# Dense SwiGLU up-projection: both activation halves in one 512-column matmul over four PSUM banks from step 2, with the halves summed on the Scalar and Vector engines

A Trainium2 kernel in raw Bass, reviewed for correctness before it was run.

## The reference

~~~python
import jax, jax.numpy as jnp
from jax import lax
import numpy as np
D_MODEL = 1024
BATCH = 1
SEQ = 256
DEPTH = 2
N_A = DEPTH // 2
N_B = DEPTH - N_A
N_DENSE = (DEPTH + 1) // 2
N_MOE = DEPTH // 2
HEAD_DIM = 128
N_HEADS_A = D_MODEL // HEAD_DIM
N_KV_HEADS_A = 2
GROUP_A = N_HEADS_A // N_KV_HEADS_A
N_IDX_HEADS = 8
IDX_DIM = 64
MAX_TOPK = 256
N_HEADS_B = D_MODEL // HEAD_DIM
ROPE_THETA = 500000.0
ROT_FRAC = 4
Q_BLOCK = 128
NORM_EPS = 1e-6
D_FF = 2816
N_EXPERTS = 8
TOP_K_EXPERTS = 2
A_Q = N_HEADS_A * HEAD_DIM
A_K = N_KV_HEADS_A * HEAD_DIM
A_V = N_KV_HEADS_A * HEAD_DIM
A_QI = N_IDX_HEADS * IDX_DIM
A_KI = IDX_DIM
A_WI = N_IDX_HEADS
A_IN = A_Q + A_K + A_V + A_QI + A_KI + A_WI
A_SPLITS = (A_Q, A_Q + A_K, A_Q + A_K + A_V, A_Q + A_K + A_V + A_QI, A_Q + A_K + A_V + A_QI + A_KI)
KV_B = 2 * N_HEADS_B * HEAD_DIM
kernel_name = "yoco_dsa_stickbreaking_moe_block"
def rms_norm(x, w):
    xf = x.astype(jnp.float32)
    y = xf * lax.rsqrt(jnp.mean(xf * xf, axis=-1, keepdims=True) + NORM_EPS)
    return (y * w.astype(jnp.float32)).astype(x.dtype)
def partial_rope(x, pos):
    d = x.shape[-1]
    r = d // ROT_FRAC
    half = r // 2
    inv = ROPE_THETA ** (-jnp.arange(half, dtype=jnp.float32) * 2.0 / r)
    ang = pos.astype(jnp.float32)[:, None] * inv[None, :]
    shape = (1, pos.shape[0]) + (1,) * (x.ndim - 3) + (half,)
    cos = jnp.cos(ang).reshape(shape).astype(x.dtype)
    sin = jnp.sin(ang).reshape(shape).astype(x.dtype)
    x1, x2, rest = x[..., :half], x[..., half:r], x[..., r:]
    return jnp.concatenate([x1 * cos - x2 * sin, x2 * cos + x1 * sin, rest], axis=-1)
def swiglu(u, w_gate_up, w_down):
    g, up = jnp.split(u @ w_gate_up, 2, axis=-1)
    return (jax.nn.silu(g) * up) @ w_down
def dsa_attention(h, norm_w, w_in, q_norm_w, k_norm_w, w_out):
    B, S, _ = h.shape
    topk = min(MAX_TOPK, S // 4)
    pos = jnp.arange(S)
    u = rms_norm(h, norm_w)
    q, k, v, qi, ki, wi = jnp.split(u @ w_in, A_SPLITS, axis=-1)
    q = q.reshape(B, S, N_KV_HEADS_A, GROUP_A, HEAD_DIM)
    k = k.reshape(B, S, N_KV_HEADS_A, HEAD_DIM)
    v = v.reshape(B, S, N_KV_HEADS_A, HEAD_DIM)
    q = partial_rope(rms_norm(q, q_norm_w), pos)
    k = partial_rope(rms_norm(k, k_norm_w), pos)
    qi = partial_rope(qi.reshape(B, S, N_IDX_HEADS, IDX_DIM), pos)
    ki = partial_rope(ki[:, :, None, :], pos)[:, :, 0, :]
    wi = wi * (N_IDX_HEADS ** -0.5)
    s_idx = jnp.arange(S)
    scale = HEAD_DIM ** -0.5
    gather = jax.vmap(lambda kb, ib: kb[ib])
    def block(i):
        start = i * Q_BLOCK
        t = start + jnp.arange(Q_BLOCK)
        qb = lax.dynamic_slice_in_dim(q, start, Q_BLOCK, axis=1)
        qib = lax.dynamic_slice_in_dim(qi, start, Q_BLOCK, axis=1)
        wib = lax.dynamic_slice_in_dim(wi, start, Q_BLOCK, axis=1)
        causal = s_idx[None, :] <= t[:, None]
        rel = jax.nn.relu(jnp.einsum('bqhd,bsd->bqhs', qib, ki).astype(jnp.float32) * (IDX_DIM ** -0.5))
        score = jnp.einsum('bqhs,bqh->bqs', rel, wib.astype(jnp.float32))
        score = jnp.where(causal[None], score, -jnp.inf)
        _, sel = lax.top_k(score, topk)
        sel_valid = sel <= t[None, :, None]
        k_sel = gather(k, sel)
        v_sel = gather(v, sel)
        logits = jnp.einsum('bqhgd,bqkhd->bqhgk', qb, k_sel).astype(jnp.float32) * scale
        logits = jnp.where(sel_valid[:, :, None, None, :], logits, -jnp.inf)
        p = jax.nn.softmax(logits, axis=-1).astype(v.dtype)
        o = jnp.einsum('bqhgk,bqkhd->bqhgd', p, v_sel)
        return o.reshape(B, Q_BLOCK, A_Q)
    o = lax.map(block, jnp.arange(S // Q_BLOCK))
    o = jnp.transpose(o, (1, 0, 2, 3)).reshape(B, S, A_Q)
    return o @ w_out
def stick_breaking_attention(h, norm_w, w_q, w_out, k_sb, v_sb):
    B, S, _ = h.shape
    u = rms_norm(h, norm_w)
    q = (u @ w_q).reshape(B, S, N_HEADS_B, HEAD_DIM)
    s_idx = jnp.arange(S)
    scale = HEAD_DIM ** -0.5
    def block(i):
        start = i * Q_BLOCK
        t = start + jnp.arange(Q_BLOCK)
        qb = lax.dynamic_slice_in_dim(q, start, Q_BLOCK, axis=1)
        strict = (s_idx[None, :] < t[:, None])[None, None]
        z = jnp.einsum('bqhd,bshd->bhqs', qb, k_sb).astype(jnp.float32) * scale
        log_beta = jax.nn.log_sigmoid(z)
        log_keep = jnp.where(strict, jax.nn.log_sigmoid(-z), 0.0)
        after = lax.cumsum(log_keep, axis=3, reverse=True) - log_keep
        a = jnp.where(strict, jnp.exp(log_beta + after), 0.0)
        o = jnp.einsum('bhqs,bshd->bqhd', a.astype(v_sb.dtype), v_sb)
        return o.reshape(B, Q_BLOCK, N_HEADS_B * HEAD_DIM)
    o = lax.map(block, jnp.arange(S // Q_BLOCK))
    o = jnp.transpose(o, (1, 0, 2, 3)).reshape(B, S, N_HEADS_B * HEAD_DIM)
    return o @ w_out
def moe_ffn(u, router_w, w_gate_up, w_down):
    B, S, D = u.shape
    tok = u.reshape(B * S, D)
    logits = (tok @ router_w).astype(jnp.float32)
    top_vals, top_idx = lax.top_k(logits, TOP_K_EXPERTS)
    gates = jax.nn.softmax(top_vals, axis=-1)
    dense_gates = jnp.sum(jax.nn.one_hot(top_idx, N_EXPERTS, dtype=jnp.float32) * gates[..., None], axis=1)
    y = jnp.zeros_like(tok)
    for e in range(N_EXPERTS):
        y = y + dense_gates[:, e:e + 1].astype(tok.dtype) * swiglu(tok, w_gate_up[e], w_down[e])
    return y.reshape(B, S, D)
def setup_inputs(seed: int = 0) -> dict:
    key = jax.random.key(seed)
    ks = iter(jax.random.split(key, 32))
    def w(shape, fan_in):
        return jax.random.normal(next(ks), shape, jnp.float32) * (fan_in ** -0.5)
    def gain(shape):
        return 1.0 + 0.02 * jax.random.normal(next(ks), shape, jnp.float32)
    return {
        "x": jax.random.normal(next(ks), (BATCH, SEQ, D_MODEL), jnp.float32),
        "a_norm_w": gain((N_A, D_MODEL)),
        "a_w_in": w((N_A, D_MODEL, A_IN), D_MODEL),
        "a_q_norm_w": gain((N_A, HEAD_DIM)),
        "a_k_norm_w": gain((N_A, HEAD_DIM)),
        "a_w_out": w((N_A, A_Q, D_MODEL), A_Q),
        "kv_norm_w": gain((D_MODEL,)),
        "kv_w": w((D_MODEL, KV_B), D_MODEL),
        "b_norm_w": gain((N_B, D_MODEL)),
        "b_w_q": w((N_B, D_MODEL, N_HEADS_B * HEAD_DIM), D_MODEL),
        "b_w_out": w((N_B, N_HEADS_B * HEAD_DIM, D_MODEL), N_HEADS_B * HEAD_DIM),
        "ffn_norm_w": gain((DEPTH, D_MODEL)),
        "dense_w_gate_up": w((N_DENSE, D_MODEL, 2 * D_FF), D_MODEL),
        "dense_w_down": w((N_DENSE, D_FF, D_MODEL), D_FF),
        "moe_router_w": w((N_MOE, D_MODEL, N_EXPERTS), D_MODEL),
        "moe_w_gate_up": w((N_MOE, N_EXPERTS, D_MODEL, 2 * D_FF), D_MODEL),
        "moe_w_down": w((N_MOE, N_EXPERTS, D_FF, D_MODEL), D_FF),
    }
def reference(x, a_norm_w, a_w_in, a_q_norm_w, a_k_norm_w, a_w_out, kv_norm_w, kv_w,
              b_norm_w, b_w_q, b_w_out, ffn_norm_w, dense_w_gate_up, dense_w_down,
              moe_router_w, moe_w_gate_up, moe_w_down):
    B, S, _ = x.shape
    h = x
    k_sb = v_sb = None
    for l in range(DEPTH):
        if l < N_A:
            h = h + dsa_attention(h, a_norm_w[l], a_w_in[l], a_q_norm_w[l], a_k_norm_w[l], a_w_out[l])
        else:
            j = l - N_A
            h = h + stick_breaking_attention(h, b_norm_w[j], b_w_q[j], b_w_out[j], k_sb, v_sb)
        u = rms_norm(h, ffn_norm_w[l])
        if l % 2 == 0:
            h = h + swiglu(u, dense_w_gate_up[l // 2], dense_w_down[l // 2])
        else:
            m = l // 2
            h = h + moe_ffn(u, moe_router_w[m], moe_w_gate_up[m], moe_w_down[m])
        if l == N_A - 1:
            kv = rms_norm(h, kv_norm_w) @ kv_w
            k_sb, v_sb = jnp.split(kv, 2, axis=-1)
            k_sb = k_sb.reshape(B, S, N_HEADS_B, HEAD_DIM)
            v_sb = v_sb.reshape(B, S, N_HEADS_B, HEAD_DIM)
    return h
_drawn_inputs = setup_inputs
def setup_inputs(seed=0):
    import zlib
    import numpy as np
    out = dict(_drawn_inputs(seed))
    spreads = {}
    factors = {'a_q_norm_w': 3.475, 'a_k_norm_w': 3.697, 'kv_norm_w': 2.736, 'b_norm_w': 3.362}
    for name, (base, spread) in spreads.items():
        noise = np.random.default_rng([zlib.crc32(name.encode()), seed]).standard_normal(out[name].shape)
        drawn = base * np.exp(spread * noise) if base else spread * noise
        out[name] = __import__('jax').numpy.asarray(drawn.astype(out[name].dtype))
    for name, factor in factors.items():
        out[name] = (out[name] * factor).astype(out[name].dtype)
    return out
~~~

## The kernel before

This version passed the check below.

Parts that the change does not touch are left out, as marked.

~~~python
import concourse.bass as bass
from concourse import mybir
from concourse.alu_op_type import AluOpType as ALU
from contextlib import ExitStack
P = 128
TOK = 256
NT = TOK // P
DM = 1024
KD = DM // P
HD = 128
NH = 8
NKV = 2
GROUP = NH // NKV
IH, ID = 8, 64
A_IN = 2120
C_K, C_V, C_QI, C_KI, C_WI = 1024, 1280, 1536, 2048, 2112
TOPK = 64
F = 2816
FSTEP = 256
STEPS = F // FSTEP
NEXP = 8
SLOTS = 96
CHUNKS = -(-TOK // SLOTS)
JOBS = NEXP * CHUNKS
RING = 4
EPS = 1e-6
SCALE = HD ** -0.5
NOT_CAUSAL = -1.0e38
TAKEN = -2.0e38
MASKED = -1.0e30
STRICT_BOUND = 2.0 ** 100
NO_SLOT = -1.0e4
K_ID, K_BEFORE, K_UPTO, K_ONES, K_IMASK, K_SLOT, K_COS, K_SIN = 0, 128, 256, 384, 512, 768, 864, 896
K_EPS, K_ROW, K_TOKEN = 928, 929, 945
K_HD_EPS = 947
K_SUM = 948
K_END = 956
NORM_A, NORM_F0, NORM_F1, NORM_KV, NORM_B = range(5)
T_IN, T_OUT, T_DENSE = 0, 5, 7
T_BQ, T_BK, T_BV, T_BO = T_DENSE + STEPS, T_DENSE + STEPS + 2, T_DENSE + STEPS + 4, T_DENSE + STEPS + 6
T_MOE = T_BO + 2
E_COLS = (1536, 1280)
GROUPS = len(E_COLS)
E_UP = 8 * GROUPS
E_RING = 8
E_SLOTS = (3, 4, 0, 1, 2, 5, 6, 7)
X_PARTS = STEPS
I_COLS, I_HALF = 584, 292
IN_TILES = {2: ((0, 256), (C_K, 256)), 3: ((256, 512),), 4: ((768, 256), (C_V, 256))}
def program(nc, x, a_norm_w, a_w_in, a_q_norm_w, a_k_norm_w, a_w_out, kv_norm_w, kv_w, b_norm_w,
# ... lines 51 to 53 left out
    ACT = mybir.ActivationFunctionType
    AX = mybir.AxisListType
    ctx = ExitStack()
    with ctx:
        def sb(name, shape, dt=f32):
            return ctx.enter_context(nc.sbuf_tensor(name, shape, dt))
        def sem(name):
            return ctx.enter_context(nc.semaphore(name))
        dn_ring = sb("dn_ring", [P, RING, 2048])
        with nc.sbuf_tensor("e_ring", [P, E_RING, 3072], f32) as e_ring:
            pass
        up_ring = sb("up_ring", [P, RING, 4096])
        up_hi = sb("up_hi", [P, 2, 2048], f32r)
        up_lo = sb("up_lo", [P, 2, 2048], f32r)
        with nc.sbuf_tensor("dn_more", [P, 2, 2048], f32) as dn_more:
            pass
        uT_in = dn_more[:, 0, :].rearrange("p (k t) -> p k t", k=KD)
        dn_hi = sb("dn_hi", [P, 2, DM], f32r)
        dn_lo = sb("dn_lo", [P, 2, DM], f32r)
        cst = sb("cst", [P, K_END])
        h = sb("h", [P, NT, DM])
        u = sb("u", [P, NT, DM])
        with nc.sbuf_tensor("e_mem", [P, 4096], f32) as e_mem:
            pass
        uT_hi = sb("uT_hi", [P, KD, TOK], f32r)
        uT_lo = sb("uT_lo", [P, KD, TOK], f32r)
        q_T = sb("q_T", [P, NH, TOK])
        hid_hi = sb("hid_hi", [P, 512], f32r)
        hid_lo = sb("hid_lo", [P, 512], f32r)
        work = sb("work", [P, 6 * 384])
        kT_a = sb("kT_a", [P, NKV, TOK])
        norm_rows = sb("norm_rows", [5 * KD, P])
        nw = sb("nw", [P, 5 * KD])
        qk_w = sb("qk_w", [P, 2, HD])
        router = sb("router", [P, KD, NEXP])
        mean_sq = sb("mean_sq", [P, 4, NT, 2])
        rs = sb("rs", [P, 4, NT])
        one_out = sb("one_out", [1, 1])
        qk_rs = sb("qk_rs", [P, NT, NH + NKV])
        q_table = sb("q_table", [P, 4, NT, 16])
        w_idx = sb("w_idx", [P, NT, IH])
        top8 = sb("top8", [P, NT, 8])
        soft = sb("soft", [P, 3, NT * NH])
        rt = sb("rt", [P, 10, NT, NEXP])
        slot_of = sb("slot_of", [P, NT, JOBS + 1])
        gate_of = sb("gate_of", [P, NT, JOBS + 1])
        n_last_job = sb("n_last_job", [P, 1], i32)
# ... lines 101 to 104 left out
        x_rows = nc.dram_tensor("x_rows", (JOBS * SLOTS, DM), f32, kind="Internal").ap()
        y_rows = nc.dram_tensor("y_rows", (JOBS * SLOTS, DM), f32, kind="Internal").ap()
# ... lines 107 to 133 left out
        qiT = spaceT[:, 2048:3072].rearrange("p (j t) -> p j t", j=IH // 2)
        kiT = take(256)
        ki2 = take(256).rearrange("p (t c) -> p t c", t=NT)
        score = [take(128), take(256)]
        rope_tmp, junk = take(576), take(4 * HD)
        bias = [hid_hi[:, 2 * P:3 * P], hid_lo[:, 0:2 * P]]
        at[0] = 0
        kT_b = take(2048).rearrange("p (h t) -> p h t", h=NH)
        v_b = take(2048).rearrange("p (t c) -> p t c", t=NT)
        att = take(3072).rearrange("p (h c) -> p h c", h=NH)
        u_flat = u[:, :, :].rearrange("p t c -> p (t c)")
        def two_heads(v):
            return v.rearrange("p (h c) -> p h c", h=2)
        sp = [two_heads(v) for v in (work[:, 0:768], work[:, 768:1536], work[:, 1536:2304], take(768))]
        minus_ones = take(P)
        not_strict = hid_hi[:, 0:P]
        ident_r = hid_hi[:, P:2 * P]
        d_silu = work[:, 0:1024].rearrange("p (b f c) -> p b f c", b=2, f=2)
        rs_wide = kT_a
        rs_diag = work[:, 2048:2304]
        d_raw = work[:, 1024:2048].rearrange("p (b f c) -> p b f c", b=2, f=2)
        def d_parts(i):
            if i == STEPS - 1:
                return uT_hi[:, 0:2, :], uT_lo[:, 0:2, :]
            return (v[:, :].rearrange("p (f c) -> p f c", f=2) for v in (hid_hi, hid_lo))
        m_hid = e_mem[:, 0:1152]
        m_pick = work[:, 1536:1536 + NT * SLOTS].rearrange("p (t c) -> p t c", t=NT)
        m_pickT = work[0:SLOTS, 1792:1792 + TOK]
        q_flat = q_T[:, :, :].rearrange("p h t -> p (h t)")
        h_T = q_T
        route_T = work[:, 0:TOK]
        router_wide = qk_w[:, :, :].rearrange("p a (k e) -> p (a k) e", e=32)
        sum_places = cst[:, K_SUM:K_SUM + NEXP]
        m_y = q_flat[0:SLOTS, 0:DM]
        m_u = q_flat[:, DM:DM + KD * SLOTS]
        m_u_now = work[:, 768:768 + KD * SLOTS]
        m_hT = e_mem[:, 1152:1152 + GROUPS * 1152].rearrange("p (g c) -> p g c", g=GROUPS)
        y_first = u
        m_x = u[:, 0, 0:768]
        m_xT = u[:, 1, 0:768]
        y_second = e_ring[:, E_SLOTS[0], 0:NT * DM].rearrange("p (t c) -> p t c", t=NT)
        with nc.psum_tensor("e_ps", [P, 8, 512], f32) as e_ps:
            pass
        pair = [ctx.enter_context(nc.psum_tensor(f"pair{i}", [P, 1024], f32)) for i in range(4)]
        gate_ps, up_ps = e_ps[:, 0:3, :], e_ps[:, 5:8, :]
        uT_bank = ((4, 5, 6, 7), (0, 1, 6, 7), (2, 3, 4, 5))
        bq_pair, bk_pair = (0, 3), (1, 2)
        gather_bank = (4, 5, 7, 3)
        bank = [pair[i // 2][:, 512 * (i % 2):512 * (i % 2) + 512] for i in range(8)]
        ident_in, consts_in, rows_in, qkw_in, router_in = (sem(n) for n in
            ("ident_in", "consts_in", "rows_in", "qkw_in", "router_in"))
        x_in = [sem(f"x_in{t}") for t in range(NT)]
        idx_first = sem("idx_first")
        warm_set, tables_set = sem("warm_set"), sem("tables_set")
        uT_act, uT_dve, in_h, in_l, proj_ps = (sem(n) for n in ("uT_act", "uT_dve", "in_h", "in_l", "proj_ps"))
        up_in = [sem(f"up_in{s}") for s in range(RING)]
        dn_in = [sem(f"dn_in{s}") for s in range(RING)]
        up_h, up_l, up_used = sem("up_h"), sem("up_l"), sem("up_used")
        dn_h, dn_l, dn_used = sem("dn_h"), sem("dn_l"), sem("dn_used")
        router_l = sem("router_l")
        nw_ps, nw_done = sem("nw_ps"), sem("nw_done")
        h_done = sem("h_done")
        sumsq, ms_done, root_done, rs_done = (sem(n) for n in ("sumsq", "ms_done", "root_done", "rs_done"))
        diag_done, wide_ps, wide_done = sem("diag_done"), sem("wide_ps"), sem("wide_done")
        down_done, gate_scaled = sem("down_done"), sem("gate_scaled")
        uT_ps, uT_h, uT_l = sem("uT_ps"), sem("uT_h"), sem("uT_l")
        proj_sb = sem("proj_sb")
        idx_roped, idx_T, idx_T_sb = sem("idx_roped"), sem("idx_T"), sem("idx_T_sb")
        idx_qk, rel_done = sem("idx_qk"), sem("rel_done")
        qk_ms, qk_root, qk_rstd, qk_roped, bias_done = (sem(n) for n in ("qk_ms", "qk_root", "qk_rstd", "qk_roped", "bias_done"))
        qk_T, qk_T_sb = sem("qk_T"), sem("qk_T_sb")
        logits_ps, rowmax_done, exp_done, prob_done = sem("logits_ps"), sem("rowmax_done"), sem("exp_done"), sem("prob_done")
        probT_ps, probT_act, probT_dve = sem("probT_ps"), sem("probT_act"), sem("probT_dve")
        o_ps, o_h, o_l = sem("o_ps"), sem("o_h"), sem("o_l")
        res_ps = sem("res_ps")
        dve_chain = sem("dve_chain")
        silu_done, hid_raw, hid_h, hid_l = sem("silu_done"), sem("hid_raw"), sem("hid_h"), sem("hid_l")
        bk_sb, bq_sb = sem("bk_sb"), sem("bq_sb")
        z_ps, z_abs, z_exp, z_log = sem("z_ps"), sem("z_abs"), sem("z_exp"), sem("z_log")
        sp_done, kept_ps, stick_done, stick_consts = sem("sp_done"), sem("kept_ps"), sem("stick_done"), sem("stick_consts")
        v_ps, v_sb = sem("v_ps"), sem("v_sb")
        hT_ps, hT_act, hT_dve = sem("hT_ps"), sem("hT_act"), sem("hT_dve")
        routeT_ps, routeT_act, routeT_dve, total_ps = sem("routeT_ps"), sem("routeT_act"), sem("routeT_dve"), sem("total_ps")
        route_ps, route_top, route_exp, sel_done = sem("route_ps"), sem("route_top"), sem("route_exp"), sem("sel_done")
        rank_ps, jobs_known = sem("rank_ps"), sem("jobs_known")
        first_gather, first_u_act, first_u_dve = sem("first_gather"), sem("first_u_act"), sem("first_u_dve")
        e_silu, e_raw, e_hT = sem("e_silu"), sem("e_raw"), sem("e_hT")
# ... lines 221 to 279 left out
        E_DN_RING = RING + 2
        FIRST = 7
        DN_LATE = 2
        DN_STEP = (8, 9, 10, 12, 13, 15, 16, 18, 19, 21, 22)
        THIRD = SLOTS // 3
# ... lines 285 to 288 left out
        def job_piece(first, i, p, k):
            return k * (2 * STEPS) + (2 * (first + i) + p)
        def buffer(ring, n, cols):
            return ring[:, n % 2, 0:cols]
        def raw_piece(n, cols=512):
# ... lines 294 to 301 left out
        def _(sp):
            for t in range(NT):
                sp.dma_start(h[:, t, :], x[0, P * t:P * t + P, :]).then_inc(x_in[t], 16)
            def columns(n, w, *blocks):
                if n >= RING:
                    sp.wait_ge(*((up_used, 2 * (n - RING + 1)) if n - RING < T_OUT else (up_l, split_end(n - RING))))
                src = w.rearrange("(k p) c -> p k c", p=P)
                cols, at = sum(size for _, size in blocks), 0
                for c0, size in blocks:
                    sp.dma_start(up_tile(n, cols)[:, :, at:at + size], src[:, :, c0:c0 + size]).then_inc(up_in[n % RING], 16)
                    at += size
            for half, k0, k1, arrived in ((0, 0, 2, idx_first), (0, 2, 4, up_in[0]), (1, 0, 4, up_in[1])):
# ... lines 314 to 327 left out
            for i in range(STEPS + DN_LATE):
                if i < STEPS:
                    n = T_DENSE + i
                    sp.wait_ge(*((up_used, 2 * (n - RING + 1)) if n - RING < T_OUT else (up_l, split_end(n - RING))))
                    for g in range(2):
                        sp.dma_start(ffn_up(n % RING)[:, :, g, :], dup[:, :, g, FSTEP * i:FSTEP * (i + 1)])\
# ... lines 334 to 356 left out
            for i in range(RING):
                sp.wait_ge(up_l, split_end(T_MOE + i - RING))
                expert_up(i, 0)
            expert_up(RING, 0)
# ... lines 361 to 396 left out
        def _(pe):
# ... lines 398 to 446 left out
            def project_split(j, half, t):
                if t == 0:
                    pe.wait_ge(up_l, 2 * j + half + 1)
                    if j == 2:
                        pe.wait_ge(in_l, half + 1)
# ... lines 452 to 454 left out
                if t == 1:
                    mm.then_inc(up_used, 1)
                elif half == 1:
                    mm.then_inc(proj_ps, 1)
            def project(j, t, ks=range(KD)):
# ... lines 460 to 467 left out
                if ks[-1] == KD - 1:
                    mm.then_inc(up_used, 1)
            def index_T():
                pe.wait_ge(idx_roped, 1)
# ... lines 472 to 522 left out
            for t in range(NT):
                index_products(0, t, (2, 3)).then_inc(up_used, 1)
            pe.wait_ge(up_in[1], up_arrived(1))
            for t in range(NT):
                index_products(1, t, range(4)).then_inc(up_used, 1)
            project_split(2, 0, 0)
            project_split(2, 0, 1)
# ... lines 530 to 572 left out
            for n in range(2 * T_OUT, 2 * T_OUT + 4):
                (_, part), half = tile_part(n), n % 2
                pe.wait_ge(up_l, n + 1)
                if n == 2 * T_OUT + 1:
                    weights_T(4)
                    weights_T(5)
                    pe.wait_ge(probT_dve, 3)
                for t in range(NT):
                    mm = token_columns(n, t, bank[2 + 2 * half + t], 512, 2 * part if half == 0 and t == 0 else None)
                    if t == 0 and part == 1:
                        mm.then_inc(res_ps, 1)
                        if half == 1:
                            uT_half(1, 0)
                    if t == 0 and n == 2 * T_OUT + 1:
                        pe.wait_ge(probT_dve, 4)
                        pe.wait_ge(probT_act, 2)
                        weighted_values(range(4, 8), 3)
                mm.then_inc(up_used, 1)
            def columns_tokens(n, p0, c0s, second_half=None, uT_before=None):
                hi, lo = (buffer(b, n, 2048).rearrange("p (k c) -> p k c", k=4) for b in (up_hi, up_lo))
                for b, c0 in enumerate(c0s):
                    if b == 2 and second_half is not None:
                        second_half()
                    for j in range(4):
                        if b == 0 and j % 2 == 0 and uT_before is not None:
                            pe.wait_ge(uT_l, uT_before + j // 2 + 1)
                        k = 4 * (n % 2) + j
                        mm = product(pair[p0][:, TOK * b:TOK * b + TOK], hi[:, j, c0:c0 + P], lo[:, j, c0:c0 + P],
                                     uT_hi[:, k, :], uT_lo[:, k, :], k == 0 and b % 2 == 0, k == KD - 1, shared=True)
                mm.then_inc(up_used, 1)
            def dense_up(i):
                for n in (2 * (T_DENSE + i), 2 * (T_DENSE + i) + 1):
                    pe.wait_ge(up_l, n + 1)
                    if i >= 2 and n % 2 == 0:
                        pe.wait_ge(hid_raw, i - 1)
                    if i == 1 and n % 2 == 0:
                        widened(1)
                    columns_tokens(n, i % 2, (0, FSTEP, P, FSTEP + P),
                                   (lambda: uT_half(1, 1)) if i == 0 and n % 2 == 0 else None,
                                   2 * (n % 2) if i == 0 else None)
            def dense_dn(i):
                d_hi, d_lo = d_parts(i)
                for f in range(2):
                    n = 2 * i + f
                    pe.wait_ge(dn_l, n + 1)
                    if f == 0:
                        pe.wait_ge(hid_l, i + 1)
                    last = n == 2 * STEPS - 1
                    for t, half in ((0, 0), (1, 0), (0, 1), (1, 1)):
                            c = slice(512 * half, 512 * half + 512)
                            mm = product(bank[4 + 2 * t + half], d_hi[:, f, P * t:P * t + P], d_lo[:, f, P * t:P * t + P],
                                         buffer(dn_hi, n, DM)[:, c], buffer(dn_lo, n, DM)[:, c], n == 0, last)
                            if last and (t, half) != (1, 1):
                                mm.then_inc(down_done, 1)
                    mm.then_inc(dn_used, 1)
            for i in range(STEPS):
                dense_up(i)
                if i > 0:
                    dense_dn(i - 1)
            dense_dn(STEPS - 1)
            uT_half(2, 0)
            uT_half(2, 1)
            for j in range(4):
                for half in range(2):
                    n = 2 * (T_BQ + j) + half
                    pe.wait_ge(up_l, n + 1)
                    if j == 1 and half == 0:
                        widened(2)
                    columns_tokens(n, (bq_pair + bk_pair)[j], (0, HD, 2 * HD, 3 * HD),
                                   (lambda: pe.wait_ge(wide_done, 2)) if j == 1 and half == 0 else None,
                                   4 + 2 * j + 2 * half if j % 2 == 0 else None)
            def sticks_z(j):
                if j == 3:
                    pe.wait_ge(stick_done, 1)
                for i in (2 * j, 2 * j + 1):
                    ps = bank[2 * (j % 3) + i % 2]
                    pe.matmul(ps[:, 0:TOK], kT_b[:, i, 0:P], q_T[:, i, :], start=True, stop=False, skip_group_check=True)
                    pe.matmul(ps[:, TOK:TOK + P], kT_b[:, i, P:TOK], q_T[:, i, P:TOK], start=False, stop=False, skip_group_check=True)
# ... lines 651 to 670 left out
            def values(m):
                n = 2 * T_BV + m
                pe.wait_ge(up_l, n + 1)
                if m == 2:
                    pe.wait_ge(v_sb, 2)
                for t in range(NT):
                    mm = token_columns(n, t, bank[6 + t])
                    if t == 0 and n % 2 == 1:
                        mm.then_inc(v_ps, 1)
                mm.then_inc(up_used, 1)
            pe.wait_ge(bk_sb, 1)
            pe.wait_ge(bq_sb, 1)
# ... lines 683 to 721 left out
            for n in range(2 * T_BO, 2 * T_BO + 4):
                (_, part), half = tile_part(n), n % 2
                pe.wait_ge(up_l, n + 1)
                if n == 2 * T_BO:
                    pe.wait_ge(stick_done, 4)
                for t in range(NT):
# ... lines 728 to 732 left out
                    if t == 0 and n == 2 * T_BO:
                        pe.wait_ge(v_sb, 4)
                        weighted_heads(1, 2)
                mm.then_inc(up_used, 1)
            pe.wait_ge(router_l, 1)
            stream_T(1, 0)
# ... lines 739 to 748 left out
            pe.matmul(bank[6][:, 0:16], before, routed.rearrange("p t e -> p (t e)"), start=True, stop=False)
            pe.matmul(bank[6][:, 8:16], ones, routed[:, 0, :], start=False, stop=True).then_inc(rank_ps, 1)
            pe.matmul(bank[5][:, 384:392], ones, routed[:, 0, :], start=True, stop=False)
            pe.matmul(bank[5][:, 384:392], ones, routed[:, 1, :], start=False, stop=True).then_inc(total_ps, 1)
            def on_third(out, a, w, place, start, stop):
                return pe.matmul(out, a, w, start=start, stop=stop, tile_position=(0, THIRD * place), skip_group_check=True)
# ... lines 755 to 768 left out
            def expert_up(k, i):
# ... lines 770 to 782 left out
                for j in range(2):
                    k_row = 2 * (tile % 4) + j
                    for n in range(3):
                        rows = m_u_now[:, SLOTS * k_row + THIRD * n:SLOTS * k_row + THIRD * n + THIRD]
                        for place in range(4):
                            out = ps[THIRD * place:THIRD * place + THIRD, n, 0:cols].rearrange("p (m c) -> p m c", c=64)
                            mm = on_third(out, rows, w[:, j, :, 64 * place:64 * place + 64], place,
                                          k_row == 0, k_row == KD - 1)
                mm.then_inc(up_used, 1)
            def hidden_third(m, f, n):
                g = m // 6
# ... lines 794 to 867 left out
        def _(act):
# ... lines 869 to 881 left out
            def dn_piece(n):
                if n % 2 == 0:
                    act.wait_ge(dn_in[(n // 2) % RING], dn_arrived(n // 2))
                if n >= 2:
                    act.wait_ge(dn_used, n - 1)
                copy(buffer(dn_hi, n, DM), ffn_dn((n // 2) % RING)[:, n % 2, :]).then_inc(dn_h, 1)
            def squares_half(n, half):
                for t in range(NT):
# ... lines 890 to 918 left out
            act.wait_ge(warm_set, 1)
            act.activation(one_out[:, :], work[0:1, 0:1], ACT.Sqrt).then_inc(up_h, 4)
            act.wait_ge(nw_done, 1)
            for b in (0, 2):
# ... lines 923 to 930 left out
            def proj_copy(j, t):
                act.wait_ge(*((proj_ps, j - 1) if j < 4 and t == 0 else (up_used, 2 * j + t + 1)))
                cols = sum(size for _, size in IN_TILES[j])
                copy(in_rows[j][:, t, :], bank[(NT * j + t) % 4][:, 0:cols], rs[:, 0, t:t + 1]).then_inc(proj_sb, 1)
            def head_squares(j, t):
                ps = bank[(NT * j + t) % 4]
# ... lines 937 to 958 left out
            def heads_T(n, ps):
                act.wait_ge(qk_T, n + 1)
                dst = kT_a[:, :, :] if n == 0 else q_T[:, 2 * (n - 1):2 * n, :]
                copy(dst, ps.rearrange("p (i t) -> p i t", i=2)).then_inc(qk_T_sb, 1)
            def exponentials(g):
                i0, n, t, ps, prob = softmax_part(g)
# ... lines 965 to 972 left out
            def weights_T(g):
                i0, n, _, ps, _ = softmax_part(g)
                act.wait_ge(probT_ps, g + 1)
                copy(probT[:, i0:i0 + n, P:], ps.rearrange("p (i s) -> p i s", i=n)).then_inc(probT_act, 1)
            act.wait_ge(uT_act, 2)
            act.wait_ge(uT_dve, 2)
            for half in range(2):
                c = slice(4 * half, 4 * half + 4)
                copy(uT_hi[:, c, :], uT_in[:, c, :]).then_inc(in_h, 1)
            up_piece(4)
            up_piece(5)
            for t in range(NT):
                act.wait_ge(up_used, 3 + t)
                act.wait_ge(rs_done, t + 1)
                for g in range(2):
# ... lines 988 to 990 left out
            for n in range(2):
                copy(qiT[:, 2 * n:2 * n + 2, :], bank[4 + n].rearrange("p (j t) -> p j t", j=2)).then_inc(idx_T_sb, 1)
            copy(kiT, bank[6][:, 0:TOK]).then_inc(idx_T_sb, 1)
            up_piece(6)
            proj_copy(2, 0)
# ... lines 996 to 1023 left out
            heads_T(4, bank[0])
            query_roots(6, 8)
            act.activation(one_out[:, :], ones[0:1, 0:1], ACT.Exp)
            output_part(0, 1)
            act.wait_ge(qk_rstd, 3)
            exponentials(4)
            exponentials(5)
            up_piece(2 * T_OUT + 2)
            weights_T(5)
            output_part(1, 3)
            up_piece(2 * T_OUT + 3)
            act.activation(one_out[:, :], ones[0:1, 0:1], ACT.Sqrt)
            squares_half(1, 0)
            up_piece(14)
            uT_half(1, 0, NORM_F0)
            up_piece(15)
            squares_half(1, 1)
            uT_half(1, 1, NORM_F0)
            roots(1)
            for i in range(STEPS):
                up_piece(2 * (T_DENSE + i + 1))
                if i < STEPS - 1:
                    up_piece(2 * (T_DENSE + i + 1) + 1)
                act.wait_ge(gate_scaled, i + 1)
                act.activation(d_silu[:, i % 2], d_silu[:, i % 2], ACT.Silu).then_inc(silu_done, 1)
                dn_piece(2 * i)
                act.wait_ge(hid_raw, i + 1)
                if 1 <= i < STEPS - 1:
                    act.wait_ge(dn_used, 2 * i)
                d_hi, d_lo = d_parts(i)
                copy(d_hi, d_raw[:, i % 2]).then_inc(hid_h, 1)
                dn_piece(2 * i + 1)
            n = 2 * T_BQ
            up_piece(n + 1)
            uT_half(2, 0, NORM_B)
            uT_half(2, 1, NORM_B)
            squares(2)
            up_piece(n + 2)
            up_piece(n + 3)
            act.wait_ge(up_used, 2 * T_BQ + 3)
            act.wait_ge(uT_l, 6)
            uT_half(2, 0, NORM_KV)
            up_piece(n + 4)
            act.wait_ge(up_used, 2 * T_BQ + 4)
            act.wait_ge(uT_l, 8)
            uT_half(2, 1, NORM_KV)
# ... lines 1070 to 1084 left out
            def values_copy(half):
                for t in range(NT):
                    if t == 0:
                        act.wait_ge(v_ps, half + 1)
                    else:
                        act.wait_ge(up_used, 2 * (T_BV + half + 1))
                    copy(v_b[:, t, 512 * half:512 * half + 512], bank[6 + t], rs[:, 2, t:t + 1]).then_inc(v_sb, 1)
            act.activation(one_out[:, :], ones[0:1, 0:1], ACT.Exp)
            for j in range(3):
# ... lines 1094 to 1111 left out
            def stream_T(half):
                act.wait_ge(hT_ps, 2 * half + 1)
                copy(h_T[:, 4 * half:4 * half + 4, 0:P], bank[4 + 2 * half].rearrange("p (j c) -> p j c", j=4)).then_inc(hT_act, 1)
            act.activation(one_out[:, :], ones[0:1, 0:1], ACT.Sqrt)
            stream_T(0)
# ... lines 1117 to 1119 left out
            act.wait_ge(routeT_ps, 1)
            copy(route_T[:, 0:P], bank[0][:, 0:P]).then_inc(routeT_act, 1)
            roots(3)
            for b, known in ((0, first_u_act), (2, e_u_now)):
# ... lines 1124 to 1133 left out
            def gathered(k):
                act.wait_ge(e_u, k + 1)
                act.wait_ge(up_used, tile_done(-1, k))
                copy(m_u_now, m_u).then_inc(e_u_now, 1)
            def silu_step(k, g, first=False):
                act.wait_ge(up_used, tile_done(8 * g + 3, k))
                if not first:
                    act.wait_ge(e_hT, group_done(g - 1, k))
                cols = hidden_cols(g)
                act.activation(m_hid[:, 0:3 * cols].rearrange("p (n c) -> p n c", n=3), gate_ps[:, :, 0:cols], ACT.Silu).then_inc(e_silu, 1)
            def result(k):
                act.wait_ge(dn_used, job_piece(STEPS, STEPS - 1, 1, k))
                act.wait_ge(y_out, 16 * k + 16)
                copy(m_y[:, 0:512], bank[3][0:SLOTS, :]).then_inc(e_y_left, 1)
                copy(m_y[0:32, 768:1024], bank[3][96:128, 0:256])
                copy(m_y[32:64, 768:1024], bank[3][96:128, 256:512]).then_inc(e_y_act, 1)
            def fetch(j):
                act.wait_ge(x_out, 16 * 2 * NT)
# ... lines 1152 to 1157 left out
            def save(k):
                act.wait_ge(e_y_act, k + 2)
                act.wait_ge(e_y_dve, k + 2)
                act.dma_start(y_rows[bass.ds(k * SLOTS, SLOTS), :], m_y).then_inc(y_out, 16)
            def iteration(k, i, last=False):
                if i == FIRST and not last:
                    fetch(k + 1)
                if i == 8 and last:
                    act.wait_ge(e_pickT, 1)
                    copy(m_pickT, bank[4][0:SLOTS, 256:256 + TOK]).then_inc(e_pickT_sb, 1)
                if i == E_UP and not last:
                    gathered(k + 1)
                if i % 8 == 3 and (i < E_UP or not last):
                    silu_step(k + i // E_UP, i % E_UP // 8)
                if i == DN_STEP[-1]:
                    result(k)
                    if not last:
                        save(k)
            def job(k, last=False):
                act.activation(one_out[:, :], ones[0:1, 0:1], ACT.Silu)
                for i in range(FIRST, E_UP + FIRST):
# ... lines 1179 to 1189 left out
        def _(pool):
# ... lines 1191 to 1204 left out
            for part in range(X_PARTS):
                pool.wait_ge(up_used, 2 * (T_DENSE + part))
                clear(x_rows, 1 + (JOBS - 1) * part // X_PARTS, 1 + (JOBS - 1) * (part + 1) // X_PARTS, x_cleared)
            pool.wait_ge(dn_used, 2 * STEPS)
# ... lines 1209 to 1268 left out
        def _(dve):
# ... lines 1270 to 1319 left out
            def add_half(tile0, first_bank, res0, half):
                for t in range(NT):
# ... lines 1322 to 1325 left out
                    c = slice(512 * half, 512 * half + 512)
                    dve.tensor_tensor(h[:, t, c], h[:, t, c], bank[first_bank + 2 * half + t], ALU.add).then_inc(h_done, 1)
            def rope(v, half, tables):
                n = v.shape[2]
# ... lines 1330 to 1343 left out
            def rope_heads(v, d, tables):
                return rope(v.rearrange("p t (n d) -> p t n d", d=d), d // 8, tables)
            dve.memset(work[:, 0:256], 0.0).then_inc(warm_set, 1)
            dve.memset(top8[:, 0, :], 0.0).then_inc(up_l, 4)
            dve.wait_ge(nw_ps, 1)
            dve.tensor_copy(nw[:, :], bank[0][:, 0:5 * KD]).then_inc(nw_done, 1)
# ... lines 1350 to 1359 left out
            for half in range(2):
                c = slice(4 * half, 4 * half + 4)
                dve.wait_ge(in_h, half + 1)
                dve.tensor_tensor(uT_lo[:, c, :], uT_in[:, c, :], uT_hi[:, c, :].bitcast(f32), ALU.subtract).then_inc(in_l, 1)
            up_piece(4)
            up_piece(5)
# ... lines 1366 to 1467 left out
            output_part(0, 1)
            row_maxima(4)
            row_maxima(5)
            normalise(4)
            normalise(5)
            weights_T(4)
            up_piece(2 * T_OUT + 2)
            output_part(1, 3)
            up_piece(2 * T_OUT + 3)
            add_half(T_OUT, 2, 0, 0)
            up_piece(14)
            uT_half(1, 1, 0, NORM_F0)
            add_half(T_OUT, 2, 0, 1)
            up_piece(15)
            uT_half(1, 1, 1, NORM_F0)
            diagonal(1)
            for i in range(STEPS):
                up_piece(2 * (T_DENSE + i + 1))
                if i == 0:
                    widen(1)
                    dve.wait_ge(wide_done, 1)
                if i < STEPS - 1:
                    up_piece(2 * (T_DENSE + i + 1) + 1)
                gate, up = (pair[i % 2][:, :].rearrange("p (f c) -> p f c", f=2)[:, :, TOK * g:TOK * g + TOK] for g in range(2))
                dve.wait_ge(up_used, 2 * (T_DENSE + i + 1))
                if i >= 2:
                    dve.wait_ge(hid_raw, i - 1)
                dve.tensor_tensor(d_silu[:, i % 2], gate, rs_wide[:, 0:1, :].to_broadcast([P, 2, TOK]), ALU.mult)\
                   .then_inc(gate_scaled, 1)
                dve.wait_ge(silu_done, i + 1)
                if i >= 2:
                    dve.wait_ge(hid_h, i - 1)
                dve.tensor_tensor(d_raw[:, i % 2], d_silu[:, i % 2], up, ALU.mult).then_inc(hid_raw, 1)
                dn_piece(2 * i)
                dve.wait_ge(hid_raw, i + 1)
                dve.wait_ge(hid_h, i + 1)
                d_hi, d_lo = d_parts(i)
                dve.tensor_tensor(d_lo, d_raw[:, i % 2], d_hi.bitcast(f32), ALU.subtract).then_inc(hid_l, 1)
                dn_piece(2 * i + 1)
            for half in range(2):
                for t in range(NT):
                    c = slice(512 * half, 512 * half + 512)
                    if (t, half) != (1, 1):
                        dve.wait_ge(down_done, NT * half + t + 1)
                    else:
                        dve.wait_ge(dn_used, 2 * STEPS)
                    dve.scalar_tensor_tensor(h[:, t, c], bank[4 + 2 * t + half], rs[:, 1, t:t + 1], h[:, t, c],
                                             ALU.mult, ALU.add).then_inc(h_done, 1)
            n = 2 * T_BQ
            uT_half(2, 2, 0, NORM_B)
            uT_half(2, 2, 1, NORM_B)
            up_piece(n + 1)
            diagonal(2)
            up_piece(n + 2)
# ... lines 1522 to 1532 left out
            uT_half(3, 2, 1, NORM_KV)
            dve.wait_ge(up_used, 2 * (T_BQ + 2))
            scaled_heads(q_T[:, 4:8, :], pair[bq_pair[1]]).then_inc(bq_sb, 1)
            up_piece(n + 5)
            up_piece(n + 6)
            dve.wait_ge(up_used, 2 * (T_BK + 1))
            scaled_heads(kT_b[:, 0:4, :], pair[bk_pair[0]], 0).then_inc(bk_sb, 1)
            up_piece(n + 7)
            up_piece(n + 8)
            dve.wait_ge(up_used, 2 * (T_BK + 2))
            scaled_heads(kT_b[:, 4:8, :], pair[bk_pair[1]], 0).then_inc(bk_sb, 1)
            up_piece(n + 9)
            def both_banks(ps):
                return ps[:, :].rearrange("p (h c) -> p h c", h=2)[:, :, 0:384]
            def softplus(j):
                dve.wait_ge(z_log, j + 1)
                dve.scalar_tensor_tensor(sp[j], both_banks(pair[j % 3]), 0.0, sp[j], ALU.max, ALU.add).then_inc(sp_done, 1)
            softplus(0)
            softplus(1)
# ... lines 1552 to 1592 left out
            reads(mark(dve.tensor_tensor(fits, fits, eq, ALU.mult)))
            dve.tensor_tensor(routed, fits, gt, ALU.add).then_inc(sel_done, 1)
            for t in range(NT):
                last = root_reciprocal(3, t)
# ... lines 1597 to 1641 left out
            def add_scattered(k, half):
                for t in range(NT):
                    c = slice(512 * half, 512 * half + 512)
                    dve.wait_ge(e_scatter, NT * half + t + 1)
                    dve.scalar_tensor_tensor(h[:, t, c], (pair[3], pair[0])[t][:, c], gate_of[:, t, bass.ds(k + 1, 1)], h[:, t, c],
                                             ALU.mult, ALU.add).then_inc(e_added, 1)
            def hidden_step(k, g):
                cols = hidden_cols(g)
                dve.wait_ge(e_silu, group_done(g, k))
                dve.wait_ge(up_used, tile_done(8 * g + 7, k))
                v = m_hid[:, 0:3 * cols].rearrange("p (n c) -> p n c", n=3)
                dve.tensor_tensor(v, v, up_ps[:, :, 0:cols], ALU.mult).then_inc(e_raw, 1)
# ... lines 1654 to 1709 left out
def shape_constants():
# ... lines 1711 to 1723 left out
    c[:, K_ROW:K_ROW + NT * NEXP] = SLOTS * np.tile(np.arange(NEXP), NT)
# ... lines 1725 to 1729 left out
_INS = ["x", "a_norm_w", "a_w_in", "a_q_norm_w", "a_k_norm_w", "a_w_out", "kv_norm_w", "kv_w", "b_norm_w",
        "b_w_q", "b_w_out", "ffn_norm_w", "dense_w_gate_up", "dense_w_down", "moe_router_w",
        "moe_w_gate_up", "moe_w_down"]
def kernel(**inputs):
# ... lines 1734 to 1739 left out
    args = [nc.dram_tensor(name, a.shape, mybir.dt.from_np(a.dtype), kind="ExternalInput").ap()
            for name, a in arrays.items()]
    args.append(nc.dram_tensor("out_0", (1, TOK, DM), mybir.dt.float32, kind="ExternalOutput").ap())
# ... lines 1743 to 1745 left out
~~~

## The change

From step `WIDE_FROM` on, the dense gate/up projection streams the high and low float32r parts of the activations through one stationary load. Each weight block then needs two matmuls per k instead of three. The high and low activation products land in the two halves of one PSUM bank. The Scalar engine copies the low halves into `d_silu`/`d_raw`, and the Vector engine adds the high halves. To make this possible, `uT_hi` and `uT_lo` become views of one tensor, and new semaphores hand the four banks back to the Tensor engine.

~~~diff
--- before.py
+++ after.py
@@ -17,8 +17,9 @@
 TOPK = 64
 F = 2816
 FSTEP = 256
 STEPS = F // FSTEP
+WIDE_FROM = 2
 NEXP = 8
 SLOTS = 96
 CHUNKS = -(-TOK // SLOTS)
 JOBS = NEXP * CHUNKS
@@ -74,10 +75,10 @@
         h = sb("h", [P, NT, DM])
         u = sb("u", [P, NT, DM])
         with nc.sbuf_tensor("e_mem", [P, 4096], f32) as e_mem:
             pass
-        uT_hi = sb("uT_hi", [P, KD, TOK], f32r)
-        uT_lo = sb("uT_lo", [P, KD, TOK], f32r)
+        uT_parts = sb("uT_parts", [P, 2, KD, TOK], f32r)
+        uT_hi, uT_lo = uT_parts[:, 0], uT_parts[:, 1]
         q_T = sb("q_T", [P, NH, TOK])
         hid_hi = sb("hid_hi", [P, 512], f32r)
         hid_lo = sb("hid_lo", [P, 512], f32r)
         work = sb("work", [P, 6 * 384])
@@ -151,8 +152,9 @@
         d_silu = work[:, 0:1024].rearrange("p (b f c) -> p b f c", b=2, f=2)
         rs_wide = kT_a
         rs_diag = work[:, 2048:2304]
         d_raw = work[:, 1024:2048].rearrange("p (b f c) -> p b f c", b=2, f=2)
+        d_both = work[:, 0:2048].rearrange("p (g b f c) -> p g b f c", g=2, b=2, f=2)
         def d_parts(i):
             if i == STEPS - 1:
                 return uT_hi[:, 0:2, :], uT_lo[:, 0:2, :]
             return (v[:, :].rearrange("p (f c) -> p f c", f=2) for v in (hid_hi, hid_lo))
@@ -175,8 +177,9 @@
         with nc.psum_tensor("e_ps", [P, 8, 512], f32) as e_ps:
             pass
         pair = [ctx.enter_context(nc.psum_tensor(f"pair{i}", [P, 1024], f32)) for i in range(4)]
         gate_ps, up_ps = e_ps[:, 0:3, :], e_ps[:, 5:8, :]
+        d_banks = e_ps[:, 0:4, :]
         uT_bank = ((4, 5, 6, 7), (0, 1, 6, 7), (2, 3, 4, 5))
         bq_pair, bk_pair = (0, 3), (1, 2)
         gather_bank = (4, 5, 7, 3)
         bank = [pair[i // 2][:, 512 * (i % 2):512 * (i % 2) + 512] for i in range(8)]
@@ -195,8 +198,10 @@
         h_done = sem("h_done")
         sumsq, ms_done, root_done, rs_done = (sem(n) for n in ("sumsq", "ms_done", "root_done", "rs_done"))
         diag_done, wide_ps, wide_done = sem("diag_done"), sem("wide_ps"), sem("wide_done")
         down_done, gate_scaled = sem("down_done"), sem("gate_scaled")
+        gate_added, up_added = sem("gate_added"), sem("up_added")
+        low_copied = sem("low_copied")
         uT_ps, uT_h, uT_l = sem("uT_ps"), sem("uT_h"), sem("uT_l")
         proj_sb = sem("proj_sb")
         idx_roped, idx_T, idx_T_sb = sem("idx_roped"), sem("idx_T"), sem("idx_T_sb")
         idx_qk, rel_done = sem("idx_qk"), sem("rel_done")
@@ -599,8 +604,25 @@
                         k = 4 * (n % 2) + j
                         mm = product(pair[p0][:, TOK * b:TOK * b + TOK], hi[:, j, c0:c0 + P], lo[:, j, c0:c0 + P],
                                      uT_hi[:, k, :], uT_lo[:, k, :], k == 0 and b % 2 == 0, k == KD - 1, shared=True)
                 mm.then_inc(up_used, 1)
+            def dense_up_wide(i):
+                for n in (2 * (T_DENSE + i), 2 * (T_DENSE + i) + 1):
+                    pe.wait_ge(up_l, n + 1)
+                    hi, lo = (buffer(b, n, 2048).rearrange("p (k c) -> p k c", k=4) for b in (up_hi, up_lo))
+                    for b, c0 in enumerate((0, FSTEP, P, FSTEP + P)):
+                        if n % 2 == 0 and b < 2:
+                            if i > WIDE_FROM:
+                                pe.wait_ge((gate_added, up_added)[b], i - WIDE_FROM)
+                            elif b == 0:
+                                pe.wait_ge(hid_raw, i)
+                        for j in range(4):
+                            k = 4 * (n % 2) + j
+                            pe.matmul(bank[b][:, :].rearrange("p (s t) -> p s t", s=2), hi[:, j, c0:c0 + P], uT_parts[:, :, k, :],
+                                      start=(k == 0), stop=False, skip_group_check=True)
+                            mm = pe.matmul(bank[b][:, 0:TOK], lo[:, j, c0:c0 + P], uT_hi[:, k, :],
+                                           start=False, stop=(k == KD - 1), skip_group_check=True)
+                    mm.then_inc(up_used, 1)
             def dense_up(i):
                 for n in (2 * (T_DENSE + i), 2 * (T_DENSE + i) + 1):
                     pe.wait_ge(up_l, n + 1)
                     if i >= 2 and n % 2 == 0:
@@ -625,9 +647,12 @@
                             if last and (t, half) != (1, 1):
                                 mm.then_inc(down_done, 1)
                     mm.then_inc(dn_used, 1)
             for i in range(STEPS):
-                dense_up(i)
+                if i < WIDE_FROM:
+                    dense_up(i)
+                else:
+                    dense_up_wide(i)
                 if i > 0:
                     dense_dn(i - 1)
             dense_dn(STEPS - 1)
             uT_half(2, 0)
@@ -1041,8 +1066,14 @@
             uT_half(1, 1, NORM_F0)
             roots(1)
             for i in range(STEPS):
                 up_piece(2 * (T_DENSE + i + 1))
+                if i >= WIDE_FROM:
+                    act.wait_ge(up_used, 2 * (T_DENSE + i + 1))
+                    act.wait_ge(hid_raw, i - 1)
+                    act.wait_ge(hid_l, i - 1)
+                    copy(d_both[:, :, i % 2], d_banks.rearrange("p (f g) (s t) -> p g f s t", g=2, s=2)[:, :, :, 1, :])\
+                        .then_inc(low_copied, 1)
                 if i < STEPS - 1:
                     up_piece(2 * (T_DENSE + i + 1) + 1)
                 act.wait_ge(gate_scaled, i + 1)
                 act.activation(d_silu[:, i % 2], d_silu[:, i % 2], ACT.Silu).then_inc(silu_done, 1)
@@ -1485,19 +1516,31 @@
                 up_piece(2 * (T_DENSE + i + 1))
                 if i == 0:
                     widen(1)
                     dve.wait_ge(wide_done, 1)
-                if i < STEPS - 1:
+                if i < STEPS - 1 and i < WIDE_FROM:
                     up_piece(2 * (T_DENSE + i + 1) + 1)
                 gate, up = (pair[i % 2][:, :].rearrange("p (f c) -> p f c", f=2)[:, :, TOK * g:TOK * g + TOK] for g in range(2))
                 dve.wait_ge(up_used, 2 * (T_DENSE + i + 1))
                 if i >= 2:
                     dve.wait_ge(hid_raw, i - 1)
+                if i >= WIDE_FROM:
+                    wide = d_banks.rearrange("p (f g) (s t) -> p f g s t", g=2, s=2)
+                    dve.wait_ge(low_copied, i - WIDE_FROM + 1)
+                    dve.tensor_tensor(d_silu[:, i % 2], wide[:, :, 0, 0, :], d_silu[:, i % 2], ALU.add).then_inc(gate_added, 1)
+                    dve.wait_ge(gate_added, i - WIDE_FROM + 1)
+                    gate = d_silu[:, i % 2]
                 dve.tensor_tensor(d_silu[:, i % 2], gate, rs_wide[:, 0:1, :].to_broadcast([P, 2, TOK]), ALU.mult)\
                    .then_inc(gate_scaled, 1)
-                dve.wait_ge(silu_done, i + 1)
                 if i >= 2:
                     dve.wait_ge(hid_h, i - 1)
+                if i >= WIDE_FROM:
+                    dve.tensor_tensor(d_raw[:, i % 2], wide[:, :, 1, 0, :], d_raw[:, i % 2], ALU.add).then_inc(up_added, 1)
+                    up = d_raw[:, i % 2]
+                    if i < STEPS - 1:
+                        up_piece(2 * (T_DENSE + i + 1) + 1)
+                    dve.wait_ge(up_added, i - WIDE_FROM + 1)
+                dve.wait_ge(silu_done, i + 1)
                 dve.tensor_tensor(d_raw[:, i % 2], d_silu[:, i % 2], up, ALU.mult).then_inc(hid_raw, 1)
                 dn_piece(2 * i)
                 dve.wait_ge(hid_raw, i + 1)
                 dve.wait_ge(hid_h, i + 1)
~~~

## The check

The check is the build for the chip, then a run in the instruction-level simulator with its race detector on. The run must end, and the outputs must be finite and agree with the reference within bounds. The ways it can end:

A. it passes
B. a data race: two accesses to the same memory (SBUF, PSUM or DRAM) that nothing orders, a PSUM bank conflict among them
C. a semaphore race: a wait that different increments can meet, or an increment or clear that is not ordered with a wait and can change what the wait sees
D. deadlock or hang: instructions wait on each other for ever, whether the build finds the cycle, the simulator stops, or the run times out
E. NaN or inf turns up in an output or on the way
F. wrong values: finite, but they differ from the reference by more than the check allows
G. a read of memory that was never written or still holds another tile's data, or an access out of bounds
H. the build refuses the kernel: no space, an operand or instruction that the hardware rules do not allow, or a check of the builder such as low-precision accumulation
I. the chip stops the program with an error

## The review, before the run

**PSUM banks 0–3 (highest risk).** Old steps alternate `pair[0]` and `pair[1]`. A wide step takes all four banks every trip, so double buffering is gone.
- Bank b is (f, g): 0 is gate f0, 1 is up f0, 2 is gate f1, 3 is up f1. This matches `(0, FSTEP, P, FSTEP + P)` and `"p (f g) (s t)"`.
- Entry at i=2 waits `hid_raw` ≥ 2. The Vector engine has then finished reading both pairs for steps 0 and 1.
- For i>2, bank 0 waits `gate_added` ≥ i-2 and bank 1 waits `up_added` ≥ i-2. Step i-1 brings each to exactly i-2. At i=10 the wait is 8, and steps 2..9 supply 8.
- The gate add reads banks 0 and 2, and the up add reads 1 and 3. Both waits come before banks 2 and 3 are written.
- While the up add runs, the Tensor engine can be only in bank 0, so no bank is shared.
- The Scalar read of all four banks precedes the gate add through `low_copied` ≥ i-1, so the same waits cover it.
- `dense_dn` keeps to banks 4–7. After the loop `uT_half(2, 0)` uses banks 2 and 3, but `dense_dn(10)` has waited `hid_l` ≥ 11, after every step-10 read.

**Written bits.** The first matmul per bank has `start=(k == 0)` and covers all 512 columns. The `lo` product then accumulates on columns 0:256 only. One group owns each bank, so no start clears another group's bits. Columns 256:512 never see `stop`, but the PSUM page of the Trainium skill says that flag has no observable effect, and group checks are skipped.

**`d_silu`/`d_raw` slots.** `d_both[:, 0, b]` is `d_silu[:, b]` and `d_both[:, 1, b]` is `d_raw[:, b]`: offsets 512b and 1024+512b.
- The Scalar write at step i waits `hid_raw` ≥ i-1 (step i-2's multiply has read `d_silu`) and `hid_l` ≥ i-1 (step i-2's subtract has read `d_raw`). `hid_l` also implies the step i-2 `hid_h`.
- Step i-1 uses the other parity.
- In-place Vector adds are followed by waits on `gate_added` and `up_added` before their results are read. The Scalar Silu is ordered by `gate_scaled` and `silu_done`.

**Deadlock.** The Vector engine now makes the second piece of step i+1 after the up add.
- Scalar step i: first piece, wait `up_used` ≥ 2(T_DENSE+i+1), low copy, second piece, wait `gate_scaled`.
- Vector step i: first piece, wait `low_copied`, gate add, scale, up add, second piece, wait `silu_done`.
- The Tensor engine finishes step i with pieces made in step i-1 and adds from step i-1, so `up_used` arrives without step i's second piece.
- `dense_dn(i-1)` needs only step i-1 results. No cycle appears.
- At i=10 both engines skip the second piece and make it after the loop, as before.

**Semaphore races.** `gate_added` and `up_added` are incremented only by the Vector engine, `low_copied` only by the Scalar engine, once per wide trip. All thresholds are cumulative.

**Layout and legality.** `uT_parts` is 2×8×256 = 4096 words, the same size and order as the two old tensors, so `e_mem` still lies over them. The moving operand `uT_parts[:, :, k, :]` is 2×256 = 512 columns and fills one bank, which is the limit. Three-dimensional moving and output patterns already occur in `expert_up`. The Vector adds take one PSUM operand and one SBUF operand. The Scalar copy has three free dims with equal shapes on both sides. Multi-bank Scalar reads already occur through `gate_ps`.

**Reuse of `uT_hi[:, 0:2, :]` at i=10.** The Scalar write waits `hid_raw` ≥ 11, after `up_used` reported the last wide matmul.

**Numerics.** The same three products are summed, with only the order changed. The gate is scaled after the sum and `up` is still unscaled, as before.

**Least trusted place:** the early reuse of banks 0–3 split between `gate_added` and `up_added`. A smaller doubt is hidden code that might rely on `uT_hi` being a tensor handle rather than a view.

Chances: A 88%, B 4%, C 1%, D 2%, E 0.5%, F 1.5%, G 1%, H 1.5%, I 0.5%.

Forecast: A

## The result

The version read memory that it had not written, or went out of bounds.

~~~text
RuntimeError: Attempt to read data for psum tensor e_ps (id: 1) accessed memory that's potentially conflicting with
  - pair0 (line 179, 
~~~

## The repair

A later version passed the same check. Against the failing version:

~~~diff
--- before.py
+++ after.py
@@ -611,21 +611,21 @@
                     hi, lo = (buffer(b, n, 2048).rearrange("p (k c) -> p k c", k=4) for b in (up_hi, up_lo))
                     for b, c0 in enumerate((0, FSTEP, P, FSTEP + P)):
                         if n % 2 == 0 and b < 2:
                             if i > WIDE_FROM:
                                 pe.wait_ge((gate_added, up_added)[b], i - WIDE_FROM)
                             elif b == 0:
                                 pe.wait_ge(hid_raw, i)
                         for j in range(4):
                             k = 4 * (n % 2) + j
-                            pe.matmul(bank[b][:, :].rearrange("p (s t) -> p s t", s=2), hi[:, j, c0:c0 + P], uT_parts[:, :, k, :],
+                            pe.matmul(d_banks[:, b, :].rearrange("p (s t) -> p s t", s=2), hi[:, j, c0:c0 + P], uT_parts[:, :, k, :],
                                       start=(k == 0), stop=False, skip_group_check=True)
-                            mm = pe.matmul(bank[b][:, 0:TOK], lo[:, j, c0:c0 + P], uT_hi[:, k, :],
+                            mm = pe.matmul(d_banks[:, b, 0:TOK], lo[:, j, c0:c0 + P], uT_hi[:, k, :],
                                            start=False, stop=(k == KD - 1), skip_group_check=True)
                     mm.then_inc(up_used, 1)
             def dense_up(i):
                 for n in (2 * (T_DENSE + i), 2 * (T_DENSE + i) + 1):
                     pe.wait_ge(up_l, n + 1)
                     if i >= 2 and n % 2 == 0:
                         pe.wait_ge(hid_raw, i - 1)
                     if i == 1 and n % 2 == 0:
                         widened(1)
~~~

## Why

The fault is a mismatch of names over the same PSUM bytes. The new Tensor engine code writes through one set of tensors, and the new readers go through another.

- **Declarations.** `e_ps` is declared `[P, 8, 512]` inside a `with` whose body is `pass`, so its space is released at once. The next line declares the four `pair{i}` tensors of 1024 words. Both sets come to 4096 words, or 16 KiB per partition, which is all of PSUM, so they lie over each other.
- **Writer.** `dense_up_wide` writes `bank[b][:, :].rearrange("p (s t) -> p s t", s=2)` and `bank[b][:, 0:TOK]`. `bank[i]` is a slice of `pair[i // 2]`, so b = 0, 1 write `pair0` and b = 2, 3 write `pair1`.
- **Readers.** `d_banks = e_ps[:, 0:4, :]` is a view of `e_ps`. The Scalar copy reads it, and so do the two Vector adds through `wide`.

The first wide trip is i = 2, because `WIDE_FROM = 2`. The Tensor engine fills banks 0 to 3 under the names `pair0` and `pair1`. The Scalar engine passes `act.wait_ge(up_used, 2 * (T_DENSE + i + 1))` and copies from `d_banks`.

The simulator then finds bytes that belong to `pair0` being read as `e_ps`, and refuses. This fits the message: the read is of "psum tensor e_ps", and the conflict is with "pair0 (line 179". Counted from the diff's hunk headers, line 179 of the new file is the `pair = [...]` line.

Semaphores cannot help. The copy comes after the matmuls as it should, and the tensor that last wrote the bytes is still the wrong one.

The Vector adds would meet the same refusal. The gate add waits on `low_copied`, and the up add follows it in the same queue, so the Scalar copy is the first of the three.

The repair changes two lines, the output operands of the two matmuls, to `d_banks[:, b, :]` and `d_banks[:, b, 0:TOK]`. All writes of `dense_up_wide` now go through `e_ps`, which is also the tensor that is read. Both lines fit the need: a second matmul left on `bank[b]` would still write columns 0:256 under a `pair` name (that half-repair is not run).

Nothing else changes: not the waits, the slots, the `start` flags or the arithmetic. If `pair0` and `pair1` follow one another from where `e_ps` begins, which the sizes and order of declaration imply, the repaired matmuls write the same addresses as before. The repair then corrects which tensor the program declares, not what the machine computes.

Several new parts stay as they were in the version that passed, so they are not the fault: the merge into `uT_parts`, `gate_added`, `up_added`, `low_copied`, `d_both`, and the moved second `up_piece`.

The older narrow steps were never exposed. `dense_up` writes `pair[i % 2]`, and the Vector engine reads `gate` and `up` from the same `pair[i % 2]`.

The message is cut off after `pair0 (line 179,`. Whether it went on to list `pair1`, and which instruction it stopped at, is not shown. That the stop is at the Scalar copy of trip i = 2 is deduced from the code.

## On a chip

Most likely no harm: a chip reads bytes by address, and the sizes in the code put `bank[b]` and `e_ps[:, b, :]` on the same bank, with the semaphores ordering write before read. The Trainium skill's PSUM page supports this, saying that the written bits belong to physical PSUM and that tensors aliasing a bank share them. The failing version was not run on a chip, and the allocator's addresses are not printed.

## The review in hindsight

The review forecast A and gave G 1%. It worked out the order of events over banks 0 to 3, and the unchanged waits in the passing repair bear that out. It went wrong by treating a bank as only an address.

The step is "Bank b is (f, g) … This matches `(0, FSTEP, P, FSTEP + P)` and `"p (f g) (s t)"`". That compared the geometry of writer and reader, which was right, and assumed that `bank[b]` and `d_banks[:, b]` are interchangeable. It did not ask which tensor each one is a view of.

A second line, "Multi-bank Scalar reads already occur through `gate_ps`", used a precedent without looking at its writer. In the expert code the matmul output is `ps[THIRD * place:THIRD * place + THIRD, n, 0:cols]`, indexed in three dimensions. That fits a view of `e_ps`, whereas every `bank[i]` has two dimensions. So the precedent pointed to writing through `e_ps` as well.

Three printed lines, read beside the new matmul outputs and the new reads, were enough: `d_banks = e_ps[:, 0:4, :]`, `bank = [pair[i // 2]...`, and the `with nc.psum_tensor("e_ps", ...)` whose body is `pass`. With a simulator that refuses bytes still belonging to another tensor, tracing each new read back to the name of its last writer shows the fault.

## What to carry to other kernels

When a kernel lays two tensors over the same memory, check for each new read that the last write of those bytes went through the same tensor, not only that it reached the same address in time. A semaphore orders the accesses but does not change which tensor the simulator holds to own the bytes. Look hardest at a change that adds a wider view for the reader and leaves the writer on the older, narrower views.
